# A change to a kernel

A Trainium2 kernel in Tile for eight cores. Each change is traced through the code before it is run; then its result is given, and at the end why.

## The inputs

From the reference program:

~~~python
D_MODEL = 1024
BATCH = 1
SEQ = 1024
DEPTH = 1
SSM_D_INNER = D_MODEL
SSM_HEAD_DIM = 64
SSM_HEADS = SSM_D_INNER // SSM_HEAD_DIM
SSM_GROUPS = 4
SSM_STATE = 128
SSM_CONV = 4
SSM_CHUNK = 128
SSM_CONV_DIM = SSM_D_INNER + 2 * SSM_GROUPS * SSM_STATE
ATT_D = D_MODEL
ATT_HEAD_DIM = 64
ATT_HEADS = ATT_D // ATT_HEAD_DIM
ATT_BLOCK = 128
RMS_EPS = 1e-6
IN_SPLITS = (SSM_D_INNER, SSM_CONV_DIM, SSM_HEADS, ATT_D, ATT_D, ATT_D, ATT_HEADS, ATT_D, D_MODEL, D_MODEL)
IN_COLS = SSM_D_INNER + SSM_CONV_DIM + SSM_HEADS + 4 * ATT_D + ATT_HEADS + 2 * D_MODEL
kernel_name = 'hybrid_ssd_fox_gated_merge'
_drawn_inputs = setup_float32
def setup_float32(seed: int = 0) -> dict:
    key = jax.random.key(0)
    ks = jax.random.split(key, 16)
    f32 = jnp.float32
    nl = DEPTH
    nrm = jax.random.normal
    x = nrm(ks[0], (BATCH, SEQ, D_MODEL), f32)
    pre_norm_g = 1.0 + 0.05 * nrm(ks[1], (nl, D_MODEL), f32)
    w_in = nrm(ks[2], (nl, D_MODEL, IN_COLS), f32) * D_MODEL ** -0.5
    conv_w = nrm(ks[3], (nl, SSM_CONV, SSM_CONV_DIM), f32) * SSM_CONV ** -0.5
    conv_b = 0.02 * nrm(ks[4], (nl, SSM_CONV_DIM), f32)
    dt0 = jnp.exp(jax.random.uniform(ks[5], (nl, SSM_HEADS), f32, minval=math.log(1e-3), maxval=math.log(1e-1)))
    dt_bias = dt0 + jnp.log(-jnp.expm1(-dt0))
    a_log = jnp.log(jax.random.uniform(ks[6], (nl, SSM_HEADS), f32, minval=1.0, maxval=16.0))
    d_skip = 1.0 + 0.1 * nrm(ks[7], (nl, SSM_HEADS), f32)
    ssm_norm_g = 1.0 + 0.05 * nrm(ks[8], (nl, SSM_D_INNER), f32)
    fgate_b = jax.random.uniform(ks[9], (nl, ATT_HEADS), f32, minval=1.0, maxval=4.0)
    w_branch_ssm = nrm(ks[10], (nl, SSM_D_INNER, D_MODEL), f32) * SSM_D_INNER ** -0.5
    w_branch_att = nrm(ks[11], (nl, ATT_D, D_MODEL), f32) * ATT_D ** -0.5
    w_out = nrm(ks[12], (nl, D_MODEL, D_MODEL), f32) * D_MODEL ** -0.5
    post_norm_g = 1.0 + 0.05 * nrm(ks[13], (nl, D_MODEL), f32)
    return {'x': x, 'pre_norm_g': pre_norm_g, 'w_in': w_in, 'conv_w': conv_w, 'conv_b': conv_b,
            'dt_bias': dt_bias, 'a_log': a_log, 'd_skip': d_skip, 'ssm_norm_g': ssm_norm_g,
            'fgate_b': fgate_b, 'w_branch_ssm': w_branch_ssm, 'w_branch_att': w_branch_att,
            'w_out': w_out, 'post_norm_g': post_norm_g}
def setup_float32(seed=0):
    import zlib
    import numpy as np
    out = dict(_drawn_inputs(seed))
    spreads = {}
    factors = {'conv_b': 2.977}
    for name, (base, spread) in spreads.items():
        noise = np.random.default_rng([zlib.crc32(name.encode()), seed]).standard_normal(out[name].shape)
        drawn = base * np.exp(spread * noise) if base else spread * noise
        out[name] = __import__('jax').numpy.asarray(drawn.astype(out[name].dtype))
    for name, factor in factors.items():
        out[name] = (out[name] * factor).astype(out[name].dtype)
    return out
def setup_inputs():
    return {k: jnp.asarray(v).astype(jnp.bfloat16) for k, v in setup_float32(0).items()}
~~~

## The kernel

This version passes the check below.

~~~python
import concourse.bass as bass
import concourse.tile as tile
from concourse import mybir
from concourse.libnrt import PhysicalAddress
from concourse.replica_groups import get_dma_mask_from_physical, logical_to_physical_core_id
F32 = mybir.dt.float32
BF = mybir.dt.bfloat16
ACT = mybir.ActivationFunctionType
ALU = mybir.AluOpType
AX = mybir.AxisListType
T = 1024
KT = 8
EPS = 1e-6
O_Z, O_XS, O_B, O_C, O_DT = 0, 1024, 2048, 2560, 3072
O_Q, O_K, O_V, O_F, O_ZA, O_GS, O_GA = 3088, 4112, 5136, 6160, 6176, 7200, 8224
def input_shard_spec():
    c8 = ("core_a", "core_b", "hbm")
    return {
        "dt_bias": (None, c8),
        "a_log": (None, c8),
        "d_skip": (None, c8),
        "fgate_b": (None, c8),
    }
class Ordered:
    def __init__(self, tc, engine):
        self._tc, self._engine = tc, engine
    def __getattr__(self, name):
        call = getattr(self._engine, name)
        def issue(*args, **kwargs):
            return self._tc.keep_in_program_order(call(*args, **kwargs))
        return issue
def kernel(tc: tile.TileContext, ins: dict, outs: list) -> None:
    nc = tc.nc
    pe, dve, act, pool, sp = (Ordered(tc, e) for e in (nc.tensor, nc.vector, nc.scalar, nc.gpsimd, nc.sync))
    win, out, x2 = ins["w_in"][0], outs[0], ins["x"][0]
    pid = nc.partition_id()
    grp = pid // 2
    groups = [list(range(8))]
    with (
        tc.sbuf_pool(name="sb", bufs=1) as sb,
        tc.psum_pool(name="ps", bufs=1) as ps,
    ):
        _n = [0]
        def S(shape, dt=BF, tag=None, bufs=1):
            _n[0] += 1
            return sb.tile(shape, dt, name=f"t{_n[0]}", tag=tag or f"t{_n[0]}", bufs=bufs)
        def P(tag, shape, dt):
            _n[0] += 1
            return ps.tile(list(shape), dt, name=f"p{_n[0]}", tag=tag, bufs=2)
        def P1(shape=(128, 512), dt=F32):
            return P("b1", shape, dt)
        def PM(shape=(128, 512), dt=F32):
            return P("mm", shape, dt)
        def P2(shape=(128, 1024), dt=F32):
            return P("b2", shape, dt)
        def load_cols(off, n, idx, width=None, tag=None):
            t = S([128, KT, width or n], tag=tag)
            sp.dma_start(out=t[:, :, 0:n], in_=win[:, bass.ds(idx * n + off, n)].rearrange("(k p) c -> p k c", p=128))
            return t
        xb = [S([128, 1024], BF, tag=f"pk{b}", bufs=2) for b in range(8)]
        rows_g = S([8, 128])
        rows = S([23, 128])
        act.dma_start(out=rows_g[:], in_=ins["pre_norm_g"][0].rearrange("(k p) -> k p", p=128))
        for b in range(8):
            sp.dma_start(out=xb[b][:], in_=x2[b * 128:(b + 1) * 128, :])
        wv = S([128, KT, 132])
        hp = S([128, 6])
        for i, off in enumerate((O_DT, O_F)):
            sp.dma_start(out=wv[:, :, 128 + 2 * i:130 + 2 * i], in_=win[:, bass.ds(pid * 2 + off, 2)].rearrange("(k p) c -> p k c", p=128))
        sp.dma_start(out=wv[:, :, 0:128], in_=win[:, bass.ds(pid * 128 + O_V, 128)].rearrange("(k p) c -> p k c", p=128))
        w_q = load_cols(O_Q, 128, pid, tag="w_q")
        for i, nm_ in enumerate(("dt_bias", "fgate_b", "a_log")):
            sp.dma_start(out=hp[:, 2 * i:2 * i + 2], in_=ins[nm_][0:1, :].to_broadcast([128, 2]))
        sp.dma_start(out=rows[0:8, :], in_=ins["ssm_norm_g"][0].rearrange("(k p) -> k p", p=128))
        for i, (off, idx) in enumerate([(0, pid), (1024, grp), (1536, grp)]):
            sp.dma_start(out=rows[8 + 4 * i:12 + 4 * i, :], in_=ins["conv_w"][0][:, bass.ds(idx * 128 + off, 128)])
            sp.dma_start(out=rows[20 + i:21 + i, :], in_=ins["conv_b"][0:1, bass.ds(idx * 128 + off, 128)])
        w_k = load_cols(O_K, 128, pid, tag="w_k")
        dsk16 = S([128, 1])
        for h in range(2):
            sp.dma_start(out=dsk16[h * 64:(h + 1) * 64, :], in_=ins["d_skip"][0:1, h:h + 1].to_broadcast([64, 1]))
        w_xs = load_cols(O_XS, 128, pid, tag="w_xs")
        w_B = load_cols(O_B, 128, grp, tag="w_B")
        w_C = load_cols(O_C, 128, grp, tag="w_C")
        w_z = load_cols(O_Z, 128, pid, tag="w_z")
        w_za = load_cols(O_ZA, 128, pid, tag="w_za")
        w_g = S([128, KT, 2048])
        for k in range(0, KT, 2):
            sp.dma_start(out=w_g[:, k:k + 2, :], in_=win[k * 128:(k + 2) * 128, O_GS:O_GS + 2048].rearrange("(k p) c -> p k c", p=128))
        w_bs = S([128, KT, 1024], tag="w_bs")
        w_ba = S([128, KT, 1024])
        for t, nm_ in ((w_bs, "w_branch_ssm"), (w_ba, "w_branch_att")):
            for k in range(0, KT, 4):
                sp.dma_start(out=t[:, k:k + 4, :], in_=ins[nm_][0][k * 128:(k + 4) * 128, :].rearrange("(k p) c -> p k c", p=128))
        x_own = [S([128, 512]) for _ in range(2)]
        pg_b = S([128, 512])
        for j in range(2):
            js = slice(j * 64, (j + 1) * 64)
            for c in range(2):
                sp.dma_start(out=x_own[c][js, :], in_=x2[bass.ds(pid * 64 + c * 512, 64), j * 512:(j + 1) * 512])
            sp.dma_start(out=pg_b[js, :], in_=ins["post_norm_g"][0:1, j * 512:(j + 1) * 512].to_broadcast([64, 512]))
        ident = S([128, 128])
        tri = S([128, 128])
        mask_qk = S([128, 128])
        mask_kq = S([128, 256])
        for t in (ident, tri, mask_qk, mask_kq):
            dve.memset(t[:], 0.0)
        pool.affine_select(out=ident[:], in_=ident[:], compare_op=ALU.not_equal, fill=1.0, base=0, pattern=[[-1, 128]], channel_multiplier=1)
        warm_w = S([128, 512])
        dve.memset(warm_w[:], 0.0)
        nhalf = S([128, 8], F32)
        dve.memset(nhalf[:], -0.5)
        warm = S([128, 1], F32)
        dve.memset(warm[:], 0.0)
        act.activation(warm[:], warm[:], ACT.Exp)
        onesf = S([128, 128], F32)
        dve.memset(onesf[:], 1.0)
        ones = S([128, 128])
        dve.memset(ones[:], 1.0)
        vx = S([128, 8, 2, 65])
        dve.memset(vx[:, :, :, 64], 1.0)
        lfp = S([128, 8, 2], F32)
        dve.memset(lfp[:, 0, :], 0.0)
        nfs = S([128, 2, 8, 4])
        dve.memset(nfs[:, :, :, 3], 1.0)
        nm = [S([128, 8, 4]) for _ in range(2)]
        for h in range(2):
            dve.memset(nm[h][:, :, 0:3], 1.0)
        raws = [S([128, 3 + T], tag=f"raw{i}") for i in range(3)]
        for r_ in raws:
            dve.memset(r_[:, 0:3], 0.0)
        QA = [S([128, T]) for _ in range(2)]
        KA = [S([128, T]) for _ in range(2)]
        ys_r = S([128, 8, 128])
        ya_r = [S([128, 8, 64]) for _ in range(2)]
        pw = PM()
        for _ in range(12):
            pe.matmul(pw[:], lhsT=warm_w[:, 0:128], rhs=warm_w[:], start=True, stop=True)
        hT = S([128, KT, T], tag="hT")
        ssx = S([128, 8], F32)
        rsx = S([128, 8], F32)
        junk_a = S([128, 1024], tag="junk")
        junk_v = S([128, 1024], tag="yt")
        smalls = S([128, 32], F32)
        def sq_a(b):
            act.activation(junk_a[:], xb[b][:], ACT.Square, accum_out=ssx[:, b:b + 1])
        def sq_v(b):
            dve.scalar_tensor_tensor(out=junk_v[:], in0=xb[b][:], scalar=1.0, in1=xb[b][:], op0=ALU.mult, op1=ALU.mult, accum_out=ssx[:, b:b + 1])
        def rstd(b):
            sl = slice(b, b + 2)
            dve.tensor_scalar(out=rsx[:, sl], in0=ssx[:, sl], scalar1=1024.0 * EPS, scalar2=None, op0=ALU.add)
            pool.tensor_tensor(out=rsx[:, sl], in0=rsx[:, sl], in1=nhalf[:, 0:2], op=ALU.pow)
        def scale(b):
            dve.tensor_scalar(out=xb[b][:], in0=xb[b][:], scalar1=rsx[:, b:b + 1], scalar2=32.0, op0=ALU.mult, op1=ALU.mult)
        def transposes(half, k, on_act):
            pt = (P1 if k % 2 else P2)((128, 512), BF)
            for j in range(4):
                pe.transpose(pt[:, j * 128:(j + 1) * 128], xb[half * 4 + j][:, k * 128:(k + 1) * 128], ident[:])
            dst = hT[:, k, half * 512:(half + 1) * 512]
            if on_act:
                act.activation(dst, pt[:], ACT.Copy, scale=smalls[:, k:k + 1])
            else:
                dve.tensor_scalar(out=dst, in0=pt[:], scalar1=smalls[:, k:k + 1], scalar2=None, op0=ALU.mult)
        u = S([128, 8, 4], F32)
        def vproj(b):
            pv = (PM if b % 2 else P1)()
            for k in range(KT):
                pe.matmul(pv[:, 0:132], lhsT=hT[:, k, b * 128:(b + 1) * 128], rhs=wv[:, k, :], start=(k == 0), stop=(k == KT - 1))
            act.copy(vx[:, b, :, 0:64], pv[:, 0:128].rearrange("p (h d) -> p h d", h=2))
            act.copy(u[:, b, :], pv[:, 128:132])
        def proj(w, half):
            p = PM()
            for k in range(KT):
                pe.matmul(p[:], lhsT=w[:, k, :], rhs=hT[:, k, half * 512:(half + 1) * 512], start=(k == 0), stop=(k == KT - 1))
            return p
        def qproj(half):
            sl = slice(half * 512, (half + 1) * 512)
            p = proj(w_q, half)
            act.activation(QA[0][0:64, sl], p[0:64, :], ACT.Copy, scale=0.125)
            dve.tensor_scalar(out=QA[1][0:64, sl], in0=p[64:128, :], scalar1=0.125, scalar2=None, op0=ALU.mult)
        def kproj(half):
            sl = slice(half * 512, (half + 1) * 512)
            p = proj(w_k, half)
            act.copy(KA[0][0:64, sl], p[0:64, :])
            dve.tensor_copy(KA[1][0:64, sl], p[64:128, :])
        sq_a(0)
        sq_v(1)
        rstd(0)
        sq_a(2)
        sq_v(3)
        rstd(2)
        psm = P1()
        pe.matmul(psm[:, 0:8], lhsT=rows_g[:], rhs=ident[0:8, 0:8], start=True, stop=True)
        act.copy(smalls[:, 0:8], psm[:, 0:8])
        sq_a(4)
        sq_a(5)
        for b in range(4):
            scale(b)
        rstd(4)
        for k in range(8):
            transposes(0, k, k % 2 == 0)
        sq_a(6)
        sq_v(7)
        rstd(6)
        scale(4)
        scale(5)
        for b in range(4):
            vproj(b)
        scale(6)
        scale(7)
        pool.affine_select(out=tri[:], in_=tri[:], compare_op=ALU.is_gt, fill=1.0, base=0, pattern=[[-1, 128]], channel_multiplier=1)
        for h in range(2):
            pool.memset(QA[h][64:67, :], 1.0)
        pool.affine_select(out=mask_qk[:], in_=mask_qk[:], compare_op=ALU.is_ge, fill=-1e30, base=0, pattern=[[-1, 128]], channel_multiplier=1)
        pool.affine_select(out=mask_kq[:], in_=mask_kq[:], compare_op=ALU.is_ge, fill=-1e30, base=-128, pattern=[[1, 256]], channel_multiplier=-1)
        trif = S([128, 128], F32)
        pool.tensor_copy(trif[:], tri[:])
        qproj(0)
        for k in range(8):
            transposes(1, k, k % 2 == 0)
        psm = PM()
        pe.matmul(psm[:, 0:23], lhsT=rows[:], rhs=ident[0:23, 0:23], start=True, stop=True)
        for b in range(4, 8):
            vproj(b)
        dve.tensor_copy(smalls[:, 8:31], psm[:, 0:23])
        dg = S([128, 12, 128])
        for i in range(12):
            pool.tensor_scalar(out=dg[:, i, :], in0=ident[:], scalar1=smalls[:, 16 + i:17 + i], scalar2=None, op0=ALU.mult)
        dsk = S([128, 1], F32)
        pool.tensor_copy(dsk[:], dsk16[:])
        dve.tensor_tensor(out=u[:], in0=u[:], in1=hp[:, 0:4].unsqueeze(1).to_broadcast([128, 8, 4]), op=ALU.add)
        ua = S([128, 32], F32)
        uf = u[:].rearrange("p b c -> p (b c)")
        act.activation(ua[:], uf, ACT.Abs)
        act.activation(ua[:], ua[:], ACT.Exp, scale=-1.0)
        aexp = S([128, 2], F32)
        act.activation(aexp[:], hp[:, 4:6], ACT.Exp)
        act.activation(ua[:], ua[:], ACT.Ln, bias=1.0)
        qproj(1)
        ua3 = ua[:].rearrange("p (b c) -> p b c", c=4)
        dt = S([128, 8, 2], F32)
        lf = S([128, 8, 2], F32)
        da = S([128, 8, 2], F32)
        dve.scalar_tensor_tensor(out=dt[:], in0=u[:, :, 0:2], scalar=0.0, in1=ua3[:, :, 0:2], op0=ALU.max, op1=ALU.add)
        dve.scalar_tensor_tensor(out=lf[:], in0=u[:, :, 2:4], scalar=0.0, in1=ua3[:, :, 2:4], op0=ALU.min, op1=ALU.subtract)
        for h in range(2):
            dve.tensor_scalar(out=da[:, :, h], in0=dt[:, :, h], scalar1=aexp[:, h:h + 1], scalar2=-1.0, op0=ALU.mult, op1=ALU.mult)
        def split(src, n, parts):
            res, cur = [], src
            for i in range(parts):
                hi = S([128, n])
                dve.tensor_copy(hi[:], cur)
                res.append(hi)
                if i + 1 < parts:
                    nxt = S([128, n], F32)
                    dve.tensor_tensor(out=nxt[:], in0=cur, in1=hi[:], op=ALU.subtract)
                    cur = nxt[:]
            return res
        daf = da[:].rearrange("p b h -> p (b h)")
        dtf = dt[:].rearrange("p b h -> p (b h)")
        d2 = split(daf, 16, 2)
        for b in range(1, 8):
            dve.tensor_tensor(out=lfp[:, b, :], in0=lfp[:, b - 1, :], in1=lf[:, b - 1, :], op=ALU.add)
        kproj(0)
        pcs = P1()
        for i in range(2):
            pe.matmul(pcs[:, 0:16], lhsT=tri[:], rhs=d2[i][:], start=(i == 0), stop=(i == 1))
        pf = P1()
        pe.matmul(pf[:, 0:16], lhsT=trif[:], rhs=lf[:].rearrange("p b h -> p (b h)"), start=True, stop=False)
        pe.matmul(pf[:, 0:16], lhsT=onesf[:], rhs=lfp[:].rearrange("p b h -> p (b h)"), start=False, stop=True)
        cs = S([128, 16], F32)
        dve.tensor_copy(cs[:], pcs[:, 0:16])
        nf = S([128, 16], F32)
        dve.tensor_scalar(out=nf[:], in0=pf[:, 0:16], scalar1=-1.0, scalar2=None, op0=ALU.mult)
        n3 = split(nf[:], 16, 3)
        for i in range(3):
            dve.tensor_copy(nfs[:, :, :, i], n3[i][:].rearrange("p (b h) -> p h b", h=2))
        kproj(1)
        seg = S([128, 2, T], F32, tag="seg")
        ecs = S([128, 2, T])
        te = S([128, 16], F32)
        dec = S([128, 16], F32)
        def decays(h, half):
            pb = P1()
            for c4 in range(4):
                c = half * 4 + c4
                for i in range(2):
                    pe.matmul(pb[:, c4 * 128:(c4 + 1) * 128], lhsT=d2[i][:, c * 2 + h:c * 2 + h + 1].to_broadcast([128, 128]), rhs=tri[:], start=(i == 0), stop=(i == 1))
            act.activation(ecs[:, h, half * 512:(half + 1) * 512], pb[:], ACT.Exp)
            for c4 in range(4):
                c = half * 4 + c4
                j = c * 2 + h
                dve.tensor_scalar(out=seg[:, h, c * 128:(c + 1) * 128], in0=pb[:, c4 * 128:(c4 + 1) * 128], scalar1=cs[:, j:j + 1], scalar2=0.0, op0=ALU.subtract, op1=ALU.min)
            ends = pb[:].rearrange("p (c l) -> p c l", l=128)[:, :, 127]
            cs_v = cs[:].rearrange("p (c h) -> p h c", h=2)[:, h, half * 4:(half + 1) * 4]
            dve.tensor_tensor(out=te[:].rearrange("p (c h) -> p h c", h=2)[:, h, half * 4:(half + 1) * 4], in0=ends, in1=cs_v, op=ALU.subtract)
            dve.tensor_copy(dec[:].rearrange("p (c h) -> p h c", h=2)[:, h, half * 4:(half + 1) * 4], ends)
        def frow(h):
            pr = P2()
            for b in range(8):
                pe.matmul(pr[64:68, b * 128:(b + 1) * 128], lhsT=nfs[:, h, b, :], rhs=ident[:], start=True, stop=True)
            act.copy(KA[h][64:68, :], pr[64:68, :])
        def raw(i, w, half):
            p = proj(w, half)
            act.copy(raws[i][:, 3 + half * 512:3 + (half + 1) * 512], p[:])
        conv = [S([128, T]) for _ in range(3)]
        xsT, BT, CT = conv
        def convs(i):
            for half in range(2):
                pc = P1()
                for j in range(4):
                    pe.matmul(pc[:], lhsT=dg[:, i * 4 + j, :], rhs=raws[i][:, j + half * 512:j + half * 512 + 512], start=(j == 0), stop=(j == 3))
                act.activation(conv[i][:, half * 512:(half + 1) * 512], pc[:], ACT.Silu, bias=smalls[:, 28 + i:29 + i])
        szT = S([128, T])
        szaT = S([128, T])
        def gateproj(w, o, half):
            p = proj(w, half)
            act.activation(o[:, half * 512:(half + 1) * 512], p[:], ACT.Silu)
        def maxpass(h, qb):
            p = P2()
            w = (qb + 1) * 128
            for c0 in range(0, w, 512):
                c1 = min(w, c0 + 512)
                last = c1 == w
                pe.matmul(p[:, c0:c1], lhsT=QA[h][0:67, qb * 128:(qb + 1) * 128], rhs=KA[h][0:67, c0:c1], start=True, stop=not last)
                if last:
                    pe.matmul(p[:, qb * 128:w], lhsT=ident[:], rhs=mask_qk[:], start=False, stop=True)
            dve.tensor_reduce(out=nm[h][:, qb, 3:4], in_=p[:, 0:w], op=ALU.max, axis=AX.X, negate=True)
        def maxrow(h):
            pm = P2()
            for b in range(8):
                pe.matmul(pm[64:68, b * 128:(b + 1) * 128], lhsT=nm[h][:, b, :], rhs=ident[:], start=True, stop=True)
            act.copy(QA[h][64:68, :], pm[64:68, :])
        steps = [(h, qb) for h in range(2) for qb in range(8)]
        def maxsteps(n):
            for _ in range(n):
                maxpass(*steps.pop(0))
        decays(0, 0)
        frow(0)
        raw(0, w_xs, 0)
        decays(0, 1)
        frow(1)
        raw(0, w_xs, 1)
        decays(1, 0)
        maxsteps(1)
        raw(1, w_B, 0)
        decays(1, 1)
        decay = S([128, 2, T], tag="dcy")
        maxsteps(1)
        raw(1, w_B, 1)
        act.activation(te[:], te[:], ACT.Exp)
        act.activation(dec[:], dec[:], ACT.Exp)
        for h in range(2):
            act.activation(decay[:, h, :], seg[:, h, :], ACT.Exp)
        w2 = S([128, 16], F32)
        dve.tensor_tensor(out=w2[:], in0=te[:], in1=dtf, op=ALU.mult)
        maxsteps(2)
        convs(0)
        maxsteps(1)
        raw(2, w_C, 0)
        maxsteps(1)
        ptx = P1((128, 1024), BF)
        for c in range(8):
            pe.transpose(ptx[:, c * 128:(c + 1) * 128], xsT[:, c * 128:(c + 1) * 128], ident[:])
        xdt = S([128, 16, 64], tag="w_xs")
        xde = S([128, 16, 64], tag="w_B")
        px3 = ptx[:].rearrange("p (c f) -> p c f", f=64)
        dve.tensor_tensor(out=xde[:], in0=px3, in1=w2[:].unsqueeze(2).to_broadcast([128, 16, 64]), op=ALU.mult)
        dve.tensor_tensor(out=xdt[:], in0=px3, in1=dtf.unsqueeze(2).to_broadcast([128, 16, 64]), op=ALU.mult)
        raw(2, w_C, 1)
        maxsteps(1)
        convs(1)
        maxsteps(1)
        convs(2)
        ptb = P1((128, 1024), BF)
        for c in range(8):
            pe.transpose(ptb[:, c * 128:(c + 1) * 128], BT[:, c * 128:(c + 1) * 128], ident[:])
        Bt = S([128, 1024], tag="w_C")
        act.copy(Bt[:], ptb[:])
        gateproj(w_z, szT, 0)
        G, CE = decay, ecs
        cbm = S([128, T], tag="w_q")
        for half in range(2):
            pcb = P1()
            for c4 in range(4):
                c = half * 4 + c4
                pe.matmul(pcb[:, c4 * 128:(c4 + 1) * 128], lhsT=BT[:, c * 128:(c + 1) * 128], rhs=CT[:, c * 128:(c + 1) * 128], start=True, stop=True)
            dve.tensor_tensor(out=cbm[:, half * 512:(half + 1) * 512].rearrange("p (c l) -> p c l", l=128), in0=pcb[:].rearrange("p (c l) -> p c l", l=128), in1=tri[:].unsqueeze(1).to_broadcast([128, 4, 128]), op=ALU.mult)
        for h in range(2):
            pool.tensor_tensor(out=CE[:, h, :], in0=CT[:], in1=ecs[:, h, :], op=ALU.mult)
        psts = [P1(), P1()]
        for c in range(8):
            pe.matmul(psts[c // 4][:, (c % 4) * 128:(c % 4 + 1) * 128], lhsT=Bt[:, c * 128:(c + 1) * 128], rhs=xde[:, 2 * c:2 * c + 2, :].rearrange("p a b -> p (a b)"), start=True, stop=True)
        prevf = S([128, 8, 128], F32, tag="seg")
        prevb = S([128, 8, 128], tag="w_k")
        dve.tensor_copy(prevf[:, 1, :], psts[0][:, 0:128])
        for c in range(2, 8):
            for h in range(2):
                hs = slice(h * 64, (h + 1) * 64)
                j = (c - 1) * 2 + h
                dve.scalar_tensor_tensor(out=prevf[:, c, hs], in0=prevf[:, c - 1, hs], scalar=dec[:, j:j + 1], in1=psts[(c - 1) // 4][:, (c - 1) % 4 * 128 + h * 64:(c - 1) % 4 * 128 + (h + 1) * 64], op0=ALU.mult, op1=ALU.add)
        maxrow(0)
        gateproj(w_z, szT, 1)
        for h in range(2):
            dve.tensor_tensor(out=G[:, h, :], in0=cbm[:], in1=decay[:, h, :], op=ALU.mult)
        maxsteps(2)
        gateproj(w_za, szaT, 0)
        maxsteps(2)
        gateproj(w_za, szaT, 1)
        act.copy(prevb[:, 1:8, :], prevf[:, 1:8, :])
        maxsteps(4)
        maxrow(1)
        with tc.collective(replica_groups=groups, shared_outs=[ys_r[:], ya_r[0][:], ya_r[1][:]], sems=3) as cc:
            hown = S([128, KT, 128], tag="raw0")
            for c in range(2):
                dve.tensor_copy(hown[:, :, c * 64:(c + 1) * 64], hT[:, :, bass.ds(pid * 64 + c * 512, 64)])
            tg = S([128, 16, 128], tag="tgate")
            def gate(q):
                p = PM()
                for j in range(4):
                    m = q * 4 + j
                    for k in range(KT):
                        pe.matmul(p[:, j * 128:(j + 1) * 128], lhsT=w_g[:, k, m * 128:(m + 1) * 128], rhs=hown[:, k, :], start=(k == 0), stop=(k == KT - 1))
                act.activation(tg[:, q * 4:(q + 1) * 4, :], p[:].rearrange("p (a b) -> p a b", b=128), ACT.Tanh, scale=0.5)
            oa = S([128, 8, 128])
            yaT = [S([128, 512], tag=f"ya{c}") for c in range(2)]
            Pk = {}
            pos = {}
            def scores(c, h, pr):
                p = P2()
                e0 = max(0, pr * 256 - c * 512)
                for i in range(2):
                    kb = 2 * pr + i
                    pe.matmul(p[:, i * 512 + e0:(i + 1) * 512], lhsT=KA[h][0:68, kb * 128:(kb + 1) * 128], rhs=QA[h][0:68, c * 512 + e0:(c + 1) * 512], start=True, stop=(kb < 4 * c))
                    if kb >= 4 * c:
                        d = i * 512 + e0
                        pe.matmul(p[:, d:d + 128 * (i + 1)], lhsT=ident[:], rhs=mask_kq[:, 128 * (1 - i):], start=False, stop=True)
                tag = pr + 2 * h if c == 0 else (pr + 4 * (1 - h))
                e = S([128, 1024], BF, tag=f"pk{tag}", bufs=2)
                act.activation(e[:].rearrange("p (i q) -> p i q", i=2)[:, :, e0:], p[:].rearrange("p (i q) -> p i q", i=2)[:, :, e0:], ACT.Exp)
                Pk[c, h, pr] = e
            def pv(c, h, qbs):
                if (c, h) not in pos:
                    pos[c, h] = P1((128, 4, 65))
                po = pos[c, h]
                for qb in qbs:
                    for kb in range(qb + 1):
                        o = (kb % 2) * 512 + (qb - 4 * c) * 128
                        pe.matmul(po[:, qb % 4, :], lhsT=Pk[c, h, kb // 2][:, o:o + 128], rhs=vx[:, kb, h, :], start=(kb == 0), stop=(kb == qb))
                if qbs[-1] % 4 < 3:
                    return
                rec = S([128, 4], F32, tag="rec", bufs=2)
                dve.reciprocal(rec[:], po[:, :, 64])
                dve.tensor_tensor(out=oa[:, 4 * c:4 * c + 4, h * 64:(h + 1) * 64], in0=po[:, :, 0:64], in1=rec[:].unsqueeze(2).to_broadcast([128, 4, 64]), op=ALU.mult)
            def send_att(c):
                pt = P1((128, 512), BF)
                for j in range(4):
                    pe.transpose(pt[:, j * 128:(j + 1) * 128], oa[:, 4 * c + j, :], ident[:])
                dve.tensor_tensor(out=yaT[c][:], in0=pt[:], in1=szaT[:, c * 512:(c + 1) * 512], op=ALU.mult)
                cc.remote_dma_broadcast_einops(ya_r[c][:], yaT[c][:], remote_sem=cc.sems[1 + c], rearrange="R p (S t) -> S p R t")
                cc.wait_inc(cc.sems[1 + c], 16, acquire=[ya_r[c][:]])
            yT = S([128, 8, 2, 64], tag="w_z")
            def ssd_out(half):
                py = P1()
                for h in range(2):
                    hs = slice(h * 64, (h + 1) * 64)
                    for c4 in range(4):
                        c = half * 4 + c4
                        o = py[hs, c4 * 128:(c4 + 1) * 128]
                        pe.matmul(o, lhsT=xdt[:, 2 * c + h, :], rhs=G[:, h, c * 128:(c + 1) * 128], start=True, stop=(c == 0))
                        if c > 0:
                            pe.matmul(o, lhsT=prevb[:, c, hs], rhs=CE[:, h, c * 128:(c + 1) * 128], start=False, stop=True)
                sl = slice(half * 512, (half + 1) * 512)
                yt = S([128, 512], tag="yt")
                dve.scalar_tensor_tensor(out=yt[:], in0=xsT[:, sl], scalar=dsk[:, 0:1], in1=py[:], op0=ALU.mult, op1=ALU.add)
                dve.tensor_tensor(out=yT[:, :, half, :], in0=yt[:].rearrange("p (s t) -> p s t", t=64), in1=szT[:, sl].rearrange("p (s t) -> p s t", t=64), op=ALU.mult)
            scores(0, 0, 0)
            scores(0, 0, 1)
            ssd_out(0)
            ssd_out(1)
            cc.remote_dma_broadcast_einops(ys_r[:], yT[:].rearrange("p s c t -> p (s c t)"), remote_sem=cc.sems[0], rearrange="R p (S t) -> S p R t")
            cc.wait_inc(cc.sems[0], 16, acquire=[ys_r[:]])
            scores(0, 1, 0)
            scores(0, 1, 1)
            gate(0)
            pv(0, 0, [0, 1, 2, 3])
            scores(1, 0, 0)
            pv(0, 1, [0, 1, 2, 3])
            scores(1, 0, 1)
            gate(1)
            send_att(0)
            scores(1, 0, 2)
            sq = S([128, 8, 128], tag="w_B")
            dve.tensor_tensor(out=sq[:], in0=ys_r[:], in1=ys_r[:], op=ALU.mult)
            pss = PM()
            for g in range(4):
                for i in range(2):
                    pe.matmul(pss[:, g:g + 1], lhsT=sq[:, 2 * g + i, :], rhs=ones[:, 0:1], start=(i == 0), stop=(i == 1))
            rg4 = S([128, 4], F32)
            dve.tensor_scalar(out=rg4[:], in0=pss[:, 0:4], scalar1=1.0 / 256, scalar2=EPS, op0=ALU.mult, op1=ALU.add)
            pool.tensor_tensor(out=rg4[:], in0=rg4[:], in1=nhalf[:, 0:4], op=ALU.pow)
            scores(1, 0, 3)
            pv(1, 0, [4, 5])
            rdg = S([128, 4, 128], tag="yt")
            for g in range(4):
                dve.tensor_scalar(out=rdg[:, g, :], in0=ident[:], scalar1=rg4[:, g:g + 1], scalar2=None, op0=ALU.mult)
            scores(1, 1, 0)
            rg = PM()
            for g in range(4):
                pe.matmul(rg[:, g * 128:(g + 1) * 128], lhsT=ones[:], rhs=rdg[:, g, :], start=True, stop=True)
            yn = S([128, 8, 128], tag="w_C")
            for r in range(8):
                dve.scalar_tensor_tensor(out=yn[:, r, :], in0=ys_r[:, r, :], scalar=smalls[:, 8 + r:9 + r], in1=rg[:, (r // 2) * 128:(r // 2 + 1) * 128], op0=ALU.mult, op1=ALU.mult)
            gate(2)
            scores(1, 1, 1)
            pv(1, 0, [6, 7])
            gate(3)
            scores(1, 1, 2)
            ms = S([128, 8, 128], tag="w_q")
            def ssm_branch(half):
                p = PM()
                for j in range(4):
                    m = half * 4 + j
                    for k in range(KT):
                        pe.matmul(p[:, j * 128:(j + 1) * 128], lhsT=w_bs[:, k, m * 128:(m + 1) * 128], rhs=yn[:, k, :], start=(k == 0), stop=(k == KT - 1))
                sl = slice(half * 4, (half + 1) * 4)
                dve.scalar_tensor_tensor(out=ms[:, sl, :], in0=tg[:, sl, :], scalar=1.0, in1=p[:].rearrange("p (a b) -> p a b", b=128), op0=ALU.add, op1=ALU.mult)
            scores(1, 1, 3)
            pv(1, 1, [4, 5])
            ssm_branch(0)
            pv(1, 1, [6, 7])
            send_att(1)
            w_o = []
            for k in range(KT):
                w_o.append(S([128, 1024], BF, tag=f"pk{k}", bufs=2))
                sp.dma_start(out=w_o[k][:], in_=ins["w_out"][0][k * 128:(k + 1) * 128, :])
            ssm_branch(1)
            dve.tensor_scalar(out=pg_b[:], in0=pg_b[:], scalar1=32.0, scalar2=None, op0=ALU.mult)
        of = [S([128, 512], tag=f"of{c}") for c in range(2)]
        def finish(c):
            mT = S([128, 8, 64], tag=f"mT{c}")
            ts = slice(c * 64, (c + 1) * 64)
            for half in range(2):
                p = PM((128, 4, 64))
                for j in range(4):
                    m = half * 4 + j
                    for k in range(KT):
                        pe.matmul(p[:, j, :], lhsT=w_ba[:, k, m * 128:(m + 1) * 128], rhs=ya_r[c][:, k, :], start=(k == 0), stop=(k == KT - 1))
                sl = slice(half * 4, (half + 1) * 4)
                dve.scalar_tensor_tensor(out=mT[:, sl, :], in0=tg[:, 8 + half * 4:12 + half * 4, ts], scalar=1.0, in1=p[:], op0=ALU.add, op1=ALU.mult)
                dve.tensor_tensor(out=mT[:, sl, :], in0=mT[:, sl, :], in1=ms[:, sl, ts], op=ALU.add)
            po = P1()
            for k in range(KT):
                for j in range(2):
                    pe.matmul(po[j * 64:(j + 1) * 64, :], lhsT=mT[:, k, :], rhs=w_o[k][:, j * 512:(j + 1) * 512], start=(k == 0), stop=(k == KT - 1))
            ss = S([128, 2], F32)
            rs = S([128, 1], F32)
            act.activation(junk_a[:, 0:512], po[:], ACT.Square, accum_out=ss[:, 0:1])
            for j in range(2):
                dve.tensor_copy(ss[j * 64:(j + 1) * 64, 1:2], ss[(1 - j) * 64:(2 - j) * 64, 0:1])
            dve.scalar_tensor_tensor(out=rs[:], in0=ss[:, 0:1], scalar=4096.0 * EPS, in1=ss[:, 1:2], op0=ALU.add, op1=ALU.add)
            pool.tensor_tensor(out=rs[:], in0=rs[:], in1=nhalf[:, 0:1], op=ALU.pow)
            t = S([128, 512], BF, tag="rc")
            dve.scalar_tensor_tensor(out=t[:], in0=po[:], scalar=rs[:, 0:1], in1=pg_b[:], op0=ALU.mult, op1=ALU.mult)
            dve.tensor_tensor(out=of[c][:], in0=t[:], in1=x_own[c][:], op=ALU.add)
        o_r = [S([128, 8, 512], tag=tag) for tag in ("hT", "w_bs")]
        with tc.collective(replica_groups=groups, shared_outs=[o_r[0][:], o_r[1][:]], sems=2) as cc:
            for c in range(2):
                finish(c)
                o2 = out[0][c * 512:(c + 1) * 512, :].rearrange("(r t) f -> t r f", t=64)
                for arm in tc.SwitchCoreId([mybir.EngineType.Pool, mybir.EngineType.SP]):
                    rank = arm.logical % 8
                    phys = logical_to_physical_core_id(arm.logical - rank, arm.node_id_4)
                    dst = PhysicalAddress.from_phys(phys, node_id=arm.node_id_4)
                    mask = get_dma_mask_from_physical(arm.pa.phys, phys)
                    cc.remote_dma(o_r[c][:, rank, :], of[c][:], remote_sem=cc.sems[c], pid=dst.pnc, routing_id=dst.rid, dma_engine_mask=mask)
                    if rank == 0:
                        arrivals = sum(
                            bin(get_dma_mask_from_physical(logical_to_physical_core_id(arm.logical + r, arm.node_id_4), phys)).count("1")
                            for r in range(8)
                        )
                        cc.wait_inc(cc.sems[c], arrivals, acquire=[o_r[c][:]])
                        for j in range(2):
                            nc.sync.dma_start(out=o2[:, :, j * 512:(j + 1) * 512], in_=o_r[c][j * 64:(j + 1) * 64, :, :])
~~~

## The check

Each version is built for the chip and then run in the instruction-level simulator with its race detector on. The run must end, and the outputs must be finite and agree with the reference within bounds. A version can fail by a data race, a semaphore race, a deadlock, NaN or inf, wrong values, a read of memory that it has not written, or a refusal by the build. The simulator fills memory that was never written with NaN and refuses most reads of bytes that still belong to an earlier tile. Tile gives a tile its slot at its first write; tiles of one tag take their slots in the order in which the code first writes them, while other ready work may be reordered; a deadlock over slots is found when the kernel is built. The race detector takes semaphore waits and drains, with what follows from them, as order. Queue order serves between TensorE's matmuls and transposes, except in the row-tile case below; on another engine it does not order a compute instruction's write after an earlier compute instruction's read, whatever the distance. It also counts as data races, when nothing orders them, two engines on one PSUM bank and 32-partition quadrant, reads included; two matmuls from different row tiles of one tiling mode into one bank and quadrant; and two Pool instructions in which different Q7 cores both read or both write the same 16 partitions, the cores being counted from each operand's start partition. A wait on an engine's compute instruction covers its earlier compute instructions. Most reads of SBUF or PSUM bytes last written under another tensor's name are refused, padding included.

## Change 1, to the kernel above

~~~diff
--- before.py
+++ after.py
@@ -134,8 +134,10 @@
         ys_r = S([128, 8, 128])
         ya_r = [S([128, 8, 64]) for _ in range(2)]
         pw = PM()
-        for _ in range(12):
-            pe.matmul(pw[:], lhsT=warm_w[:, 0:128], rhs=warm_w[:], start=True, stop=True)
+        def warm_up(n):
+            for _ in range(n):
+                pe.matmul(pw[:], lhsT=warm_w[:, 0:128], rhs=warm_w[:], start=True, stop=True)
+        warm_up(11)
         hT = S([128, KT, T], tag="hT")
         ssx = S([128, 8], F32)
         rsx = S([128, 8], F32)
@@ -182,7 +184,7 @@
             sl = slice(half * 512, (half + 1) * 512)
             p = proj(w_k, half)
             act.copy(KA[0][0:64, sl], p[0:64, :])
-            dve.tensor_copy(KA[1][0:64, sl], p[64:128, :])
+            act.copy(KA[1][0:64, sl], p[64:128, :])
         sq_a(0)
         sq_v(1)
         rstd(0)
@@ -192,6 +194,7 @@
         psm = P1()
         pe.matmul(psm[:, 0:8], lhsT=rows_g[:], rhs=ident[0:8, 0:8], start=True, stop=True)
         act.copy(smalls[:, 0:8], psm[:, 0:8])
+        warm_up(4)
         sq_a(4)
         sq_a(5)
         for b in range(4):
@@ -236,7 +239,6 @@
         aexp = S([128, 2], F32)
         act.activation(aexp[:], hp[:, 4:6], ACT.Exp)
         act.activation(ua[:], ua[:], ACT.Ln, bias=1.0)
-        qproj(1)
         ua3 = ua[:].rearrange("p (b c) -> p b c", c=4)
         dt = S([128, 8, 2], F32)
         lf = S([128, 8, 2], F32)
@@ -256,6 +258,7 @@
                     dve.tensor_tensor(out=nxt[:], in0=cur, in1=hi[:], op=ALU.subtract)
                     cur = nxt[:]
             return res
+        qproj(1)
         daf = da[:].rearrange("p b h -> p (b h)")
         dtf = dt[:].rearrange("p b h -> p (b h)")
         d2 = split(daf, 16, 2)
@@ -336,14 +339,14 @@
             for _ in range(n):
                 maxpass(*steps.pop(0))
         decays(0, 0)
-        frow(0)
         raw(0, w_xs, 0)
         decays(0, 1)
-        frow(1)
+        frow(0)
         raw(0, w_xs, 1)
         decays(1, 0)
         maxsteps(1)
         raw(1, w_B, 0)
+        frow(1)
         decays(1, 1)
         decay = S([128, 2, T], tag="dcy")
         maxsteps(1)
@@ -359,6 +362,9 @@
         maxsteps(1)
         raw(2, w_C, 0)
         maxsteps(1)
+        hown = S([128, KT, 128], tag="raw0")
+        for c in range(2):
+            dve.tensor_copy(hown[:, :, c * 64:(c + 1) * 64], hT[:, :, bass.ds(pid * 64 + c * 512, 64)])
         ptx = P1((128, 1024), BF)
         for c in range(8):
             pe.transpose(ptx[:, c * 128:(c + 1) * 128], xsT[:, c * 128:(c + 1) * 128], ident[:])
@@ -368,16 +374,16 @@
         dve.tensor_tensor(out=xde[:], in0=px3, in1=w2[:].unsqueeze(2).to_broadcast([128, 16, 64]), op=ALU.mult)
         dve.tensor_tensor(out=xdt[:], in0=px3, in1=dtf.unsqueeze(2).to_broadcast([128, 16, 64]), op=ALU.mult)
         raw(2, w_C, 1)
-        maxsteps(1)
+        maxsteps(2)
         convs(1)
-        maxsteps(1)
+        maxsteps(2)
         convs(2)
+        maxsteps(1)
         ptb = P1((128, 1024), BF)
         for c in range(8):
             pe.transpose(ptb[:, c * 128:(c + 1) * 128], BT[:, c * 128:(c + 1) * 128], ident[:])
         Bt = S([128, 1024], tag="w_C")
         act.copy(Bt[:], ptb[:])
-        gateproj(w_z, szT, 0)
         G, CE = decay, ecs
         cbm = S([128, T], tag="w_q")
         for half in range(2):
@@ -386,34 +392,33 @@
                 c = half * 4 + c4
                 pe.matmul(pcb[:, c4 * 128:(c4 + 1) * 128], lhsT=BT[:, c * 128:(c + 1) * 128], rhs=CT[:, c * 128:(c + 1) * 128], start=True, stop=True)
             dve.tensor_tensor(out=cbm[:, half * 512:(half + 1) * 512].rearrange("p (c l) -> p c l", l=128), in0=pcb[:].rearrange("p (c l) -> p c l", l=128), in1=tri[:].unsqueeze(1).to_broadcast([128, 4, 128]), op=ALU.mult)
+            if half == 0:
+                gateproj(w_z, szT, 0)
         for h in range(2):
             pool.tensor_tensor(out=CE[:, h, :], in0=CT[:], in1=ecs[:, h, :], op=ALU.mult)
+        maxrow(0)
+        maxsteps(1)
+        gateproj(w_z, szT, 1)
         psts = [P1(), P1()]
         for c in range(8):
             pe.matmul(psts[c // 4][:, (c % 4) * 128:(c % 4 + 1) * 128], lhsT=Bt[:, c * 128:(c + 1) * 128], rhs=xde[:, 2 * c:2 * c + 2, :].rearrange("p a b -> p (a b)"), start=True, stop=True)
         prevf = S([128, 8, 128], F32, tag="seg")
         prevb = S([128, 8, 128], tag="w_k")
         dve.tensor_copy(prevf[:, 1, :], psts[0][:, 0:128])
+        maxsteps(1)
         for c in range(2, 8):
             for h in range(2):
                 hs = slice(h * 64, (h + 1) * 64)
                 j = (c - 1) * 2 + h
                 dve.scalar_tensor_tensor(out=prevf[:, c, hs], in0=prevf[:, c - 1, hs], scalar=dec[:, j:j + 1], in1=psts[(c - 1) // 4][:, (c - 1) % 4 * 128 + h * 64:(c - 1) % 4 * 128 + (h + 1) * 64], op0=ALU.mult, op1=ALU.add)
-        maxrow(0)
-        gateproj(w_z, szT, 1)
+        gateproj(w_za, szaT, 0)
+        maxsteps(1)
+        gateproj(w_za, szaT, 1)
+        act.copy(prevb[:, 1:8, :], prevf[:, 1:8, :])
+        maxsteps(1)
         for h in range(2):
             dve.tensor_tensor(out=G[:, h, :], in0=cbm[:], in1=decay[:, h, :], op=ALU.mult)
-        maxsteps(2)
-        gateproj(w_za, szaT, 0)
-        maxsteps(2)
-        gateproj(w_za, szaT, 1)
-        act.copy(prevb[:, 1:8, :], prevf[:, 1:8, :])
-        maxsteps(4)
-        maxrow(1)
         with tc.collective(replica_groups=groups, shared_outs=[ys_r[:], ya_r[0][:], ya_r[1][:]], sems=3) as cc:
-            hown = S([128, KT, 128], tag="raw0")
-            for c in range(2):
-                dve.tensor_copy(hown[:, :, c * 64:(c + 1) * 64], hT[:, :, bass.ds(pid * 64 + c * 512, 64)])
             tg = S([128, 16, 128], tag="tgate")
             def gate(q):
                 p = PM()
@@ -476,20 +481,20 @@
                 dve.tensor_tensor(out=yT[:, :, half, :], in0=yt[:].rearrange("p (s t) -> p s t", t=64), in1=szT[:, sl].rearrange("p (s t) -> p s t", t=64), op=ALU.mult)
             scores(0, 0, 0)
             scores(0, 0, 1)
+            maxrow(1)
             ssd_out(0)
             ssd_out(1)
             cc.remote_dma_broadcast_einops(ys_r[:], yT[:].rearrange("p s c t -> p (s c t)"), remote_sem=cc.sems[0], rearrange="R p (S t) -> S p R t")
             cc.wait_inc(cc.sems[0], 16, acquire=[ys_r[:]])
             scores(0, 1, 0)
+            gate(0)
             scores(0, 1, 1)
-            gate(0)
             pv(0, 0, [0, 1, 2, 3])
             scores(1, 0, 0)
+            gate(1)
+            scores(1, 0, 1)
             pv(0, 1, [0, 1, 2, 3])
-            scores(1, 0, 1)
-            gate(1)
             send_att(0)
-            scores(1, 0, 2)
             sq = S([128, 8, 128], tag="w_B")
             dve.tensor_tensor(out=sq[:], in0=ys_r[:], in1=ys_r[:], op=ALU.mult)
             pss = PM()
@@ -499,23 +504,23 @@
             rg4 = S([128, 4], F32)
             dve.tensor_scalar(out=rg4[:], in0=pss[:, 0:4], scalar1=1.0 / 256, scalar2=EPS, op0=ALU.mult, op1=ALU.add)
             pool.tensor_tensor(out=rg4[:], in0=rg4[:], in1=nhalf[:, 0:4], op=ALU.pow)
+            scores(1, 0, 2)
+            gate(2)
             scores(1, 0, 3)
-            pv(1, 0, [4, 5])
             rdg = S([128, 4, 128], tag="yt")
             for g in range(4):
                 dve.tensor_scalar(out=rdg[:, g, :], in0=ident[:], scalar1=rg4[:, g:g + 1], scalar2=None, op0=ALU.mult)
             scores(1, 1, 0)
+            pv(1, 0, [4, 5])
             rg = PM()
             for g in range(4):
                 pe.matmul(rg[:, g * 128:(g + 1) * 128], lhsT=ones[:], rhs=rdg[:, g, :], start=True, stop=True)
             yn = S([128, 8, 128], tag="w_C")
             for r in range(8):
                 dve.scalar_tensor_tensor(out=yn[:, r, :], in0=ys_r[:, r, :], scalar=smalls[:, 8 + r:9 + r], in1=rg[:, (r // 2) * 128:(r // 2 + 1) * 128], op0=ALU.mult, op1=ALU.mult)
-            gate(2)
+            gate(3)
             scores(1, 1, 1)
             pv(1, 0, [6, 7])
-            gate(3)
-            scores(1, 1, 2)
             ms = S([128, 8, 128], tag="w_q")
             def ssm_branch(half):
                 p = PM()
@@ -525,60 +530,71 @@
                         pe.matmul(p[:, j * 128:(j + 1) * 128], lhsT=w_bs[:, k, m * 128:(m + 1) * 128], rhs=yn[:, k, :], start=(k == 0), stop=(k == KT - 1))
                 sl = slice(half * 4, (half + 1) * 4)
                 dve.scalar_tensor_tensor(out=ms[:, sl, :], in0=tg[:, sl, :], scalar=1.0, in1=p[:].rearrange("p (a b) -> p a b", b=128), op0=ALU.add, op1=ALU.mult)
+            scores(1, 1, 2)
+            ssm_branch(0)
             scores(1, 1, 3)
-            pv(1, 1, [4, 5])
-            ssm_branch(0)
-            pv(1, 1, [6, 7])
+            ssm_branch(1)
+            pv(1, 1, [4, 5, 6, 7])
             send_att(1)
             w_o = []
             for k in range(KT):
                 w_o.append(S([128, 1024], BF, tag=f"pk{k}", bufs=2))
                 sp.dma_start(out=w_o[k][:], in_=ins["w_out"][0][k * 128:(k + 1) * 128, :])
-            ssm_branch(1)
             dve.tensor_scalar(out=pg_b[:], in0=pg_b[:], scalar1=32.0, scalar2=None, op0=ALU.mult)
         of = [S([128, 512], tag=f"of{c}") for c in range(2)]
-        def finish(c):
-            mT = S([128, 8, 64], tag=f"mT{c}")
+        mT = [[S([128, 4, 64], tag=f"mT{c}{i}") for i in range(2)] for c in range(2)]
+        pos_o, rss = {}, {}
+        def att_branch(c, half):
+            p = PM((128, 4, 64))
+            for j in range(4):
+                m = half * 4 + j
+                for k in range(KT):
+                    pe.matmul(p[:, j, :], lhsT=w_ba[:, k, m * 128:(m + 1) * 128], rhs=ya_r[c][:, k, :], start=(k == 0), stop=(k == KT - 1))
             ts = slice(c * 64, (c + 1) * 64)
-            for half in range(2):
-                p = PM((128, 4, 64))
-                for j in range(4):
-                    m = half * 4 + j
-                    for k in range(KT):
-                        pe.matmul(p[:, j, :], lhsT=w_ba[:, k, m * 128:(m + 1) * 128], rhs=ya_r[c][:, k, :], start=(k == 0), stop=(k == KT - 1))
-                sl = slice(half * 4, (half + 1) * 4)
-                dve.scalar_tensor_tensor(out=mT[:, sl, :], in0=tg[:, 8 + half * 4:12 + half * 4, ts], scalar=1.0, in1=p[:], op0=ALU.add, op1=ALU.mult)
-                dve.tensor_tensor(out=mT[:, sl, :], in0=mT[:, sl, :], in1=ms[:, sl, ts], op=ALU.add)
-            po = P1()
+            t = mT[c][half]
+            dve.scalar_tensor_tensor(out=t[:], in0=tg[:, 8 + half * 4:12 + half * 4, ts], scalar=1.0, in1=p[:], op0=ALU.add, op1=ALU.mult)
+            dve.tensor_tensor(out=t[:], in0=t[:], in1=ms[:, half * 4:(half + 1) * 4, ts], op=ALU.add)
+        def out_proj(c):
+            po = pos_o[c] = P1()
             for k in range(KT):
                 for j in range(2):
-                    pe.matmul(po[j * 64:(j + 1) * 64, :], lhsT=mT[:, k, :], rhs=w_o[k][:, j * 512:(j + 1) * 512], start=(k == 0), stop=(k == KT - 1))
+                    pe.matmul(po[j * 64:(j + 1) * 64, :], lhsT=mT[c][k // 4][:, k % 4, :], rhs=w_o[k][:, j * 512:(j + 1) * 512], start=(k == 0), stop=(k == KT - 1))
             ss = S([128, 2], F32)
-            rs = S([128, 1], F32)
+            rs = rss[c] = S([128, 1], F32)
             act.activation(junk_a[:, 0:512], po[:], ACT.Square, accum_out=ss[:, 0:1])
             for j in range(2):
                 dve.tensor_copy(ss[j * 64:(j + 1) * 64, 1:2], ss[(1 - j) * 64:(2 - j) * 64, 0:1])
             dve.scalar_tensor_tensor(out=rs[:], in0=ss[:, 0:1], scalar=4096.0 * EPS, in1=ss[:, 1:2], op0=ALU.add, op1=ALU.add)
             pool.tensor_tensor(out=rs[:], in0=rs[:], in1=nhalf[:, 0:1], op=ALU.pow)
+        def post_norm(c):
             t = S([128, 512], BF, tag="rc")
-            dve.scalar_tensor_tensor(out=t[:], in0=po[:], scalar=rs[:, 0:1], in1=pg_b[:], op0=ALU.mult, op1=ALU.mult)
+            dve.scalar_tensor_tensor(out=t[:], in0=pos_o[c][:], scalar=rss[c][:, 0:1], in1=pg_b[:], op0=ALU.mult, op1=ALU.mult)
             dve.tensor_tensor(out=of[c][:], in0=t[:], in1=x_own[c][:], op=ALU.add)
         o_r = [S([128, 8, 512], tag=tag) for tag in ("hT", "w_bs")]
+        def send(cc, c):
+            o2 = out[0][c * 512:(c + 1) * 512, :].rearrange("(r t) f -> t r f", t=64)
+            for arm in tc.SwitchCoreId([mybir.EngineType.Pool, mybir.EngineType.SP]):
+                rank = arm.logical % 8
+                phys = logical_to_physical_core_id(arm.logical - rank, arm.node_id_4)
+                dst = PhysicalAddress.from_phys(phys, node_id=arm.node_id_4)
+                mask = get_dma_mask_from_physical(arm.pa.phys, phys)
+                cc.remote_dma(o_r[c][:, rank, :], of[c][:], remote_sem=cc.sems[c], pid=dst.pnc, routing_id=dst.rid, dma_engine_mask=mask)
+                if rank == 0:
+                    arrivals = sum(
+                        bin(get_dma_mask_from_physical(logical_to_physical_core_id(arm.logical + r, arm.node_id_4), phys)).count("1")
+                        for r in range(8)
+                    )
+                    cc.wait_inc(cc.sems[c], arrivals, acquire=[o_r[c][:]])
+                    for j in range(2):
+                        nc.sync.dma_start(out=o2[:, :, j * 512:(j + 1) * 512], in_=o_r[c][j * 64:(j + 1) * 64, :, :])
         with tc.collective(replica_groups=groups, shared_outs=[o_r[0][:], o_r[1][:]], sems=2) as cc:
-            for c in range(2):
-                finish(c)
-                o2 = out[0][c * 512:(c + 1) * 512, :].rearrange("(r t) f -> t r f", t=64)
-                for arm in tc.SwitchCoreId([mybir.EngineType.Pool, mybir.EngineType.SP]):
-                    rank = arm.logical % 8
-                    phys = logical_to_physical_core_id(arm.logical - rank, arm.node_id_4)
-                    dst = PhysicalAddress.from_phys(phys, node_id=arm.node_id_4)
-                    mask = get_dma_mask_from_physical(arm.pa.phys, phys)
-                    cc.remote_dma(o_r[c][:, rank, :], of[c][:], remote_sem=cc.sems[c], pid=dst.pnc, routing_id=dst.rid, dma_engine_mask=mask)
-                    if rank == 0:
-                        arrivals = sum(
-                            bin(get_dma_mask_from_physical(logical_to_physical_core_id(arm.logical + r, arm.node_id_4), phys)).count("1")
-                            for r in range(8)
-                        )
-                        cc.wait_inc(cc.sems[c], arrivals, acquire=[o_r[c][:]])
-                        for j in range(2):
-                            nc.sync.dma_start(out=o2[:, :, j * 512:(j + 1) * 512], in_=o_r[c][j * 64:(j + 1) * 64, :, :])
+            att_branch(0, 0)
+            att_branch(0, 1)
+            out_proj(0)
+            att_branch(1, 0)
+            post_norm(0)
+            att_branch(1, 1)
+            send(cc, 0)
+            out_proj(1)
+            post_norm(1)
+            send(cc, 1)
~~~

### Trace

1. The hunks, in the diff's order.
 - `warm_up(n)` replaces the loop. It runs 11 matmuls into `pw` (tag `mm`) and 4 more after the first `psm`.
 - `kproj` moves `KA[1][0:64]` from DVE to ACT, reading PSUM partitions 64 to 127.
 - `qproj(1)` moves below the `dt`, `lf`, `da` work.
 - `frow(0)` and `frow(1)` move later (tag `b2`).
 - `hown` (tag `raw0`) moves ahead of the collective.
 - `maxsteps` counts change. `maxrow(0)`, the gate projections, the `prevb` copy and the `G` products move, and `maxrow(1)` goes in after two `scores` calls.
 - `gate`, `scores`, `pv` and `ssm_branch` are reordered (tags `mm`, `b2`, `b1`, `pk*`).
 - `finish` splits into `att_branch`, `out_proj` and `post_norm`, with `mT` as four [128,4,64] tiles. `send` wraps the remote DMA code.

2. Does the second warm-up hold a bank that another tile needs? Between `warm_up(11)` and `warm_up(4)` the code allocates `psm = P1()`, tag `b1`, and no `PM`. `pw` keeps one of two `mm` slots until the last of the 15 matmuls, and the first `vproj` (b=0) takes the other. Each warm-up matmul has `start=True` and `warm_w` is memset. This closes.

3. `kproj` on ACT: `act.copy(KA[1][0:64, sl], p[64:128, :])` reads fp32 PSUM and writes bf16 SBUF. ScalarE may read PSUM, and 64 lanes starting at 64 feed 64 lanes starting at 0, the same shift DVE made before. Both copies of `p` now sit on one engine, so no two engines share those reads. This closes.

4. `frow` order. The first `maxsteps(1)` takes step (0,0), which reads `KA[0][0:67]`. Rows 64 to 67 come from `frow(0)`, now before `raw(0, w_xs, 1)`, so they are written first. `KA[1]` rows come from `frow(1)` before `decays(1, 1)`, and h=1 starts only at the ninth step. Columns of `KA` come from both `kproj` halves earlier. This closes.

5. `hown` in `raw0`: the previous owner is `raws[0]`, last read by `convs(0)`, which is issued above. Its source `hT` is complete after `transposes(1, k)`. Its first reader is `gate(0)`. No cycle arises.

6. The step counts: does `steps`, of length 2*8 = 16, still empty before `maxrow(1)`? The calls in the new text, in order:
 - after `decays(1, 0)`: 1, total 1, step (0,0);
 - after `decay`: 1, total 2;
 - before `convs(0)`: 2, total 4;
 - after `convs(0)`: 1, total 5;
 - after `raw(2, w_C, 0)`: 1, total 6, step (0,5);
 - after `raw(2, w_C, 1)`: 2, total 8, ending with (0,7);
 - after `convs(1)`: 2, total 10, (1,0) and (1,1);
 - after `convs(2)`: 1, total 11, (1,2);
 - after `maxrow(0)`: 1, total 12, (1,3);
 - after the `prevf[:, 1, :]` copy: 1, total 13, (1,4);
 - after `gateproj(w_za, szaT, 0)`: 1, total 14, (1,5);
 - after the `prevb` copy: 1, total 15, (1,6).

 No later hunk calls `maxsteps`. The old text had 1+1+2+1+1+1+1 = 8, then 2+2+4 = 8, total 16. The old calls of 1 and 1 around `convs(1)`, and 2, 2 and 4 later, became 2, 2, 1 and four single calls. That is 9 in place of 10. `maxpass(1, 7)` is never issued.

7. What depends on step (1,7)? `maxpass` ends with `dve.tensor_reduce(out=nm[h][:, qb, 3:4], ...)`. For `nm[1]` the other writer is `dve.memset(nm[h][:, :, 0:3], 1.0)`, which covers columns 0 to 2 only. So `nm[1][:, 7, 3]` has no writer, on any of 128 partitions. `nm[1]` has its own tag, so no other tile's bytes lie there: the bytes were never written.

8. Is it read? `maxrow(1)`, now after `scores(0, 0, 1)`, loops b from 0 to 7. At b=0 the stationary operand `nm[1][:, 0, :]` is [128,4] with column 3 from step (1,0). At b=4 it is from (1,4). At b=7 `lhsT=nm[1][:, 7, :]` includes the unwritten column 3. The matmul reads it with `ident`, and row 67 of `pm`, columns 896 to 1023, takes it in. `act.copy(QA[1][64:68, :], pm[64:68, :])` would carry it to `scores(1, 1, pr)`, which use K=68 rows. The unwritten fill is NaN there, so the first event is the read by `pe.matmul` of never written memory, and NaN would follow from it.

9. Could something refuse or deadlock earlier, at build? Tag `b1`: `psts` holds both slots from its matmuls to the `prevf` loop. Between them lies only `maxsteps(1)`, on `b2`. `gateproj` uses `mm`. `pos[1, 0]` holds one slot from `pv(1, 0, [4, 5])` to `[6, 7]`, with `rg`, `gate(3)` and `scores` on other tags. `pos_o[0]` holds one until `post_norm(0)`, and `out_proj(1)` comes after. No cycle.

10. Tags `pk0` to `pk7`, two slots each: `pk0` gets `xb[0]`, e(0,0,0), e(1,1,0), `w_o[0]`. The fourth waits for `pv(0, 0)`, issued earlier. `pk4` gets `xb[4]`, e(1,0,0), `w_o[4]`, and the third waits only for the transposes. `w_q` holds `w_q`, `cbm`, `ms`, and `cbm` ends with the `G` products before the collective. `w_z` passes to `yT` after `gateproj(w_z, szT, 1)`. These close.

11. `mT[c][k // 4][:, k % 4, :]`: k=0 gives tile 0 row 0, k=4 gives tile 1 row 0, k=7 gives tile 1 row 3. Both tiles are written by `att_branch(c, 0)` and `att_branch(c, 1)` before `out_proj(c)`. `ms` is written by both `ssm_branch` calls inside the first collective. `send(cc, 0)` follows `post_norm(0)`, and each `sems[c]` has one wait. These close.

12. Weighing: the single fault is certain on every schedule, since no instruction writes `nm[1][:, 7, 3]` and a matmul reads it. No build refusal, slot cycle or race was found ahead of it. The forecast is a failure as a read of memory never written; if the simulator reports the fill value instead, it would be named as NaN.

Verdict before the run: it reads memory that it has not written, or goes out of bounds (chance of passing: 3 in 100).

### Result

The version read memory that it had not written, or went out of bounds.

~~~text
concourse.bass_interp.WorkerFailure: Worker process crashed during simulation: 1 (exit code 1), 2 (exit code 1), 3 (exit code 1), 4 (exit code 1), 5 (exit code 1), 6 (exit code 1), 7 (exit code 1), 8 (exit code 1)
Worker 1 raised RuntimeError: Attempt to read data for sbuf tensor t40_207 (id: 45) accessed memory that's partially uninitialized
(The other workers' errors are in this exception's `raised`, and on stderr.)
~~~

## Trying a fix

Steps 6 to 8 found this. Counting `S` and `P` calls makes `t40` in `t40_207` the tile `nm[1]`; its column 3 at block 7 is the uninitialized part. The call after the `prevb` copy can take the missing sixteenth step, before `maxrow(1)`; `nm[0]` gets all eight.

~~~diff
--- before.py
+++ after.py
@@ -416,5 +416,5 @@
         gateproj(w_za, szaT, 1)
         act.copy(prevb[:, 1:8, :], prevf[:, 1:8, :])
-        maxsteps(1)
+        maxsteps(2)
         for h in range(2):
             dve.tensor_tensor(out=G[:, h, :], in0=cbm[:], in1=decay[:, h, :], op=ALU.mult)
~~~

The count becomes 16, so `maxpass(1, 7)` writes the last column of `nm[1]` before `maxrow(1)` reads it and before rows 64 to 67 of `QA[1]` are rewritten. The extra tile uses tag `b2`, whose two slots are each freed by the `tensor_reduce` on them, so no slot cycle arises. `hown`, the `pk` tags, the split `mT` and the second collective show no hidden fault on a recount; a race in the untested tail remains the main risk. Chance of passing: 90 in 100.

The patched version passed the check.

The pass confirms that the sixteenth step was all that the check missed; the patched version was not run on a chip. The patch cures the fault, since `maxpass(1, 7)` now computes the column that `maxrow(1)` reads. It adds no order beyond what the sixteenth step itself needs and keeps the whole redistribution, giving up only the single step after the `prevb` copy, where two now stand. A `maxsteps(1)` after the `G` products would also come before `maxrow(1)`.

## Why change 1 failed

The deciding rule, that SBUF is written before it is read, comes from the check. Before the change, the final `maxsteps(4)` emptied `steps` directly ahead of `maxrow(1)`.

By the code a chip is exposed too (not run): whatever bytes lie there become the softmax shift of the last 128 queries of head 1. A finite shift cancels in `rec` unless `Exp` over- or underflows; a NaN or inf would not.

The trace in hindsight. Steps 6 to 8 decided it, and their count holds.

One step is false. Step 2 says "the first `vproj` (b=0) takes the other" `mm` slot; `pv = (PM if b % 2 else P1)()` gives b=0 a `b1` slot, and b=1 takes the `mm` slot. Its conclusion still holds.

Step 12's doubt, a refused read or NaN first, is settled: the read was refused. The trace named no second fault, and the patched version showed none.

To carry over. When a change redistributes calls that pop a work list, add up all the counts against the list's length. Then check, for each loop that reads the results, that the last entry it needs is issued before it: eight steps before `maxrow(0)`, sixteen before `maxrow(1)`.
